# A change to a kernel

A Trainium2 kernel in raw Bass. Each change is traced through the code before it is run; then its result is given, and at the end why.

## The inputs

From the reference program:

~~~python
D_MODEL = 1024
BATCH = 1
SEQ = 1024
DEPTH = 2
GRID_W = 64
CTX_LEN = 256
HEAD_DIM = 64
EPS = 1e-6
A_HEADS = 8
A_KV_HEADS = 2
A_GROUP = A_HEADS // A_KV_HEADS
A_Q = A_HEADS * HEAD_DIM
A_KV = A_KV_HEADS * HEAD_DIM
A_IN = A_Q + 2 * A_KV
Q_BLOCK = 128
ROPE_THETA = 10000.0
ROPE_FREQS = HEAD_DIM // 4
B_GROUPS = 8
B_CH = 64
B_WIDTH = B_GROUPS * B_CH
CHUNK = 128
C_HEADS = 8
C_W = C_HEADS * HEAD_DIM
NA_MAX_ROWS = 8
NA_COLS = 16
D_CH = 512
CONV_W = 31
MIX_WIDTH = A_Q + B_WIDTH
EVEN_IN = A_IN + 2 * B_WIDTH
ODD_IN = 3 * C_W + 2 * D_CH
N_EVEN = (DEPTH + 1) // 2
N_ODD = DEPTH // 2
N_EXPERTS = 16
N_GROUPS = 4
EXPERTS_PER_GROUP = N_EXPERTS // N_GROUPS
TOPK_GROUPS = 1
TOP_K = 2
D_EXPERT = 512
MOE_BLOCK = 256
kernel_name = 'hybrid_flow_backbone'
~~~

The reference program's inputs, by name, type and shape:

~~~text
x: float32 [1, 1024, 1024]
c: float32 [1, 1024]
ctx: float32 [1, 256, 1024]
c_ctx: float32 [1024]
router_w: float32 [1024, 16]
router_b: float32 [16]
ada_w: float32 [2, 1024, 6144]
ada_b: float32 [2, 6144]
norm1_g: float32 [2, 1024]
norm2_g: float32 [2, 1024]
ev_w_in: float32 [1, 1024, 1792]
ev_w_out: float32 [1, 1024, 1024]
a_q_norm: float32 [1, 64]
a_k_norm: float32 [1, 64]
b_v_norm: float32 [1, 512]
b_ws: float32 [1, 8, 128, 128]
b_bs: float32 [1, 8, 128]
od_w_in: float32 [1, 1024, 2560]
od_w_out: float32 [1, 1024, 1024]
c_q_norm: float32 [1, 64]
c_k_norm: float32 [1, 64]
c_rpb: float32 [1, 8, 15, 31]
d_dw: float32 [1, 31, 512]
d_dw_b: float32 [1, 512]
d_ln_g: float32 [1, 512]
d_ln_b: float32 [1, 512]
moe_w_gate: float32 [2, 16, 1024, 512]
moe_w_up: float32 [2, 16, 1024, 512]
moe_w_down: float32 [2, 16, 512, 1024]
~~~

## The kernel

This version passes the check below. Parts that the changes do not touch are left out, as marked.

~~~python
from contextlib import ExitStack
import numpy as np
import concourse.bass as bass
from concourse import mybir
F32 = mybir.dt.float32
F32R = mybir.dt.float32r
I32 = mybir.dt.int32
ALU = mybir.AluOpType
ACT = mybir.ActivationFunctionType
AX = mybir.AxisListType
P = 128
D = 1024
KD = D // P
SEQ, CTX = 1024, 256
LT, CT = SEQ // P, CTX // P
NT = LT + CT
HD = 64
GRID_W = 64
# ... lines 19 to 25 left out
NE, NGRP, EPG = 16, 4, 4
# ... lines 27 to 36 left out
def bc(ap, dim, n):
    v = ap.unsqueeze(dim)
    shape = list(v.shape)
    shape[dim] = n
    return v.to_broadcast(shape)
# ... lines 42 to 48 left out
class Phase:
    def __init__(self, nc, name):
        self.nc, self.name, self.ctx, self.sems = nc, name, ExitStack(), []
# ... lines 52 to 59 left out
    def sb(self, name, shape, dt=F32):
        return self.ctx.enter_context(self.nc.sbuf_tensor(f"{self.name}_{name}", shape, dt))
    def alias(self, name, other, shape, dt=F32):
        at = self.nc.lookup_mloc(other).addr
        return self.nc.alloc_sbuf_tensor_at(f"{self.name}_{name}", shape, dt, offset=at)
    def ps(self, name, shape, dt=F32):
        return self.ctx.enter_context(self.nc.psum_tensor(f"{self.name}_{name}", shape, dt))
    def sem(self, name):
        self.sems.append(self.nc.alloc_semaphore(f"{self.name}_{name}"))
        return self.sems[-1]
# ... lines 70 to 95 stand in the diff
                          ).then_inc(self.w_in[u % self.RING], 16)
    def product(self, pe, s):
        for i in range(KD):
            u = s * KD + i
            pe.wait_ge(self.w_in[u % self.RING], 16 * (u // self.RING + 1))
            for n in range(4):
                mm = self.nc.tensor.matmul(self.acc[s][self.group(n), :], self.k.sT[:, i, :], self.w[u % self.RING][:, n * 512:(n + 1) * 512],
                                           start=(i == 0), stop=(i == KD - 1))
            mm.then_inc(self.w_used, 1)
    def add_bias(self, dve, s):
        if s == 0:
            dve.wait_ge(self.b_in, 64)
        dve.wait_ge(self.w_used, KD * (s + 1))
        for n in range(4):
            self.nc.vector.tensor_tensor(self.row[self.group(n), s, :], self.acc[s][self.group(n), :], self.bias[self.group(n), s, :],
                                         ALU.add).then_inc(self.row_ready, 1)
# ... lines 112 to 121 stand in the diff
        cT = ph.sb("cT", [P, KD, 2])
        c_in, silu_done = ph.sem("c_in"), ph.sem("silu_done")
        with nc.Block() as block:
            @block.sync
            def _(sp):
                for v, src in enumerate((c[0, :], c_ctx)):
                    sp.dma_start(cT[:, :, v], src.rearrange("(k p) -> p k", p=P),
                                 allow_slow_non_contiguous=True).then_inc(c_in, 16)
                part.load(sp)
            @block.scalar
            def _(act):
                part.load_bias(act)
                act.wait_ge(c_in, 32)
                nc.scalar.activation(k.sT[:, :, :], cT[:, :, :], ACT.Silu).then_inc(silu_done, 1)
                for i in range(len(weights.pieces) + 1):
                    if i < len(weights.pieces):
                        weights.load(act, i, i + 1)
                    if i:
# ... lines 140 to 157 stand in the diff
                    part.add_bias(dve, s)
class NormStage:
    def __init__(self, ph, k, l, tiles, src_of, two_streams):
# ... lines 161 to 189 left out
    def load(self, sp, i):
        if i >= 2:
            sp.wait_ge(self.pt_full, 2 * (i - 1))
        sp.dma_start(self.x[i % 2][:, :], self.src_of(self.tiles[i])).then_inc(self.x_in[i % 2], 16)
# ... lines 194 to 252 left out
    def product(self, out, i, w_hi, w_lo, cols):
        a, b = cols
        hi, lo = self.hi[i % 2], self.lo[i % 2]
        for c in range(KD):
            for n, (l, r) in enumerate(((hi, w_hi), (hi, w_lo), (lo, w_hi))):
                mm = self.nc.tensor.matmul(out, l[:, c, :], r[:, c, a:b], start=(c == 0 and n == 0),
                                           stop=(c == KD - 1 and n == 2))
        return mm
# ... lines 261 to 271 left out
    def __init__(self, ph, name, chunks, cols, src_of, raw=None, ring=2):
        self.RAW = ring
        self.nc, self.cols, self.src_of = ph.nc, cols, src_of
        self.half = cols // 2
# ... lines 276 to 281 left out
    def load(self, sp, a=0, b=None):
        for i, (c, h) in list(enumerate(self.pieces))[a:b]:
            if i >= self.RAW:
                sp.wait_ge(self.lo_done, i - self.RAW + 1)
            sp.dma_start(self.raw[i % self.RAW][:, :], self.src_of(c)[:, h * self.half:(h + 1) * self.half]
                         ).then_inc(self.raw_in[i % self.RAW], 16)
# ... lines 288 to 302 left out
def project_even(nc, k, w, q_norm, k_norm, v_norm, ws, bs, rope):
    with Phase(nc, "pe") as ph:
# ... lines 305 to 322 left out
        kT_hi = ph.sb("kT_hi", [P, 2, P], F32R)
# ... lines 324 to 334 left out
        S = {x: ph.sem(x) for x in (
            "small_in bs_in rope_ready ws_ready gemm_q gemm_kv gemm_u gemm_v sq_q stat_q rqk_done qn_done v_copied "
            "r1_done r2_done q_ready k_ready q_out0 q_out1 kT_full kT_hi kT_done u_done vz_done sqv_done statv_done rv_done "
            "vn_done mix_full m_ready m_out0 m_out1 chain_v chain_p").split()}
# ... lines 339 to 341 left out
        with nc.Block() as block:
            @block.sync
            def _(sp):
                ns.load_columns(sp)
                for i in range(NT):
                    ns.load(sp, i)
                for p in range(2):
                    sp.wait_ge(q_out[p], 16 * (NT // 2))
                    sp.wait_ge(m_out[p], 16 * (NT // 2))
# ... lines 351 to 377 left out
                        nc.scalar.activation(k.v0[:, tiles[j], :], ps_kv[:, 128:256], ACT.Copy).then_inc(S["v_copied"], 1)
# ... lines 379 to 512 left out
            def _(pe):
# ... lines 514 to 536 left out
                for j in range(NT):
# ... lines 538 to 550 left out
                    ns.product(ps_kv[:, 0:256], j, w.hi, w.lo, (512, 768)).then_inc(S["gemm_kv"], 1)
# ... lines 552 to 554 left out
                    ns.product(ps_u[:, :], j, w.hi, w.lo, (768, 1280)).then_inc(S["gemm_u"], 1)
                    if j:
                        pe.wait_ge(S["vz_done"], j)
                    ns.product(ps_v[:, :], j, w.hi, w.lo, (1280, 1792)).then_inc(S["gemm_v"], 1)
# ... lines 559 to 565 stand in the diff
    NQ = SEQ // QT
    with Phase(nc, "pc") as ph:
# ... lines 568 to 571 left out
        acc = [ph.sb(f"acc{q}", [P, CC, QT]) for q in range(NQ)]
# ... lines 573 to 583 left out
        S = {x: ph.sem('conv_' + x) for x in (
# ... lines 585 to 590 stand in the diff
            @block.sync
            def _(sp):
# ... lines 593 to 598 stand in the diff
                    sp.wait_ge(S["silu_done"], CC * (q + 1))
                    sp.dma_start(k.mT_d.rearrange("(c p) t -> p c t", p=P)[:, :, q * QT:(q + 1) * QT], acc[q][:, :, :]
                                 ).then_inc(S["stored"], 16)
                sp.wait_ge(S["stored"], 16 * NQ)
            @block.scalar
            def _(act):
                act.dma_start(taps_in[:, :], dw).then_inc(S["taps_in"], 16)
# ... lines 606 to 646 left out
                for q in range(NQ):
# ... lines 648 to 650 left out
# ... lines 651 to 657 stand in the diff
                ns.root(pool, 0)
                for i in range(LT):
# ... lines 660 to 662 left out
                    if i < PC:
# ... lines 664 to 669 stand in the diff
                EARLY = 6
                def convolve(q, a, b):
                    dve.wait_ge(S["yT_done"], min(4 * q + 5, LT))
                    for t in range(a, b):
                        for c in DVE_CHUNKS:
                            src = yT[:, c, q * QT + t:q * QT + t + QT]
# ... lines 676 to 728 left out
            def _(pe):
# ... lines 730 to 764 left out
                for q in range(NQ):
# ... lines 766 to 777 left out
                    total(ps_mu[:, :], acc[q], "mu_full")
                    pe.wait_ge(S["squared"], q + 1)
# ... lines 780 to 796 stand in the diff
        sq = ph.sb("sq", [P, 2 * BW])
        stat, r = ph.sb("stat", [P, 2 * H]), ph.sb("r", [P, 2 * H])
# ... lines 799 to 805 stand in the diff
            return 16 * (5 * (j // 2 + 1) if j < LT else 5 * (LT // 2) + 3)
        def first(j):
# ... lines 808 to 810 left out
        with nc.Block() as block:
            @block.sync
            def _(sp):
                ns.load_columns(sp)
                ns.load(sp, 0)
# ... lines 816 to 829 stand in the diff
# ... lines 830 to 834 left out
                    if i:
# ... lines 836 to 844 left out
                        if j >= 2:
                            act.wait_ge(head_out[j % 2], stored(j - 2))
                        nc.scalar.activation(v[j % 2][:, :], ps_v[:, :], ACT.Copy).then_inc(S["v_copied"], 1)
                        act.wait_ge(S["kT_full"], i)
                        nc.scalar.activation(k_hi[j % 2][:, :, :], ps_kT[:, :].rearrange("p (c t) -> p c t", c=4), ACT.Copy
                                             ).then_inc(S["kT_hi"], 1)
                        if j < LT:
# ... lines 852 to 890 stand in the diff
# ... lines 891 to 894 left out
                    if i:
# ... lines 896 to 900 left out
                        nc.gpsimd.tensor_tensor(r[:, h0:], stat[:, h0:], bc(k.mhalf[:, 0], 1, 2 * H - h0), ALU.pow
                                                ).then_inc(S["r_done"], 1)
                        pool.wait_ge(S["qk_done"], i)
# ... lines 904 to 918 stand in the diff
# ... lines 919 to 997 left out
        self.steps, self.first, self.last = [], {}, {}
# ... lines 999 to 1005 left out
        nt = len(self.tiles)
        for what in self.prepare(0):
# ... lines 1008 to 1021 left out
        for _, what in self.finish(nt - 1):
# ... lines 1023 to 1033 left out
    def finish(self, i):
        return [(1, ('normal', i)), (3, ('mixed', i)), (5, ('out', i, 0)), (8, ('out', i, 1)), (11, ('square', i)), (12, ('mean', i)),
                (13, ('norm', i)), (16, ('h', i, 0)), (16, ('h', i, 1)), (18, ('router', i))]
# ... lines 1037 to 1044 left out
    def event(self, what, *a):
        if what in ('q', 'max', 'shift', 'mixed', 'h'):
            b = self.next_bank
            self.banks[(what, *a)] = (b, self.uses[b])
            self.uses[b] += 1
            self.next_bank = 1 - b
        if what == 'drain':
            self.drains[a] = len(self.drains)
        self.events.append((what, *a))
def attend_even(nc, k, w_out):
    plan = EvenPlan()
    tiles, steps, nt = plan.tiles, plan.steps, len(plan.tiles)
# ... lines 1057 to 1068 left out
        gain, sums, total, aT = ph.sb("gain", [P, D]), ph.sb("sums", [P, 512]), ph.sb("total", [P, 512]), ph.sb("aT", [P, 512])
# ... lines 1070 to 1078 left out
        zero = ph.sb("zero", [P, D])
# ... lines 1080 to 1083 left out
        S = {n: ph.sem(n) for n in (
            "q_in m_in x_in rows_in rows_ready rw_in rw_hi_done rw_ready ones_ready copied scored exp_done valued drained q_hi q_lo max_done "
            "nmx_zero nmx_done shifted summed aT_ready a_hi a_lo m_hi g_full tmp_ready x_added x_stored sq_done ms_done rstd_done "
            "n_scaled h_ready h_stored h_hi router_full router_done zero_ready zeroed").split()}
# ... lines 1088 to 1420 left out
class OddPlan:
    def __init__(self):
        self.units = [(h, g) for h in range(8) for g in range(2)]
        self.steps, self.first, self.last = [], {}, {}
# ... lines 1425 to 1440 left out
        for s in range(2):
            self.event('scores', s)
        nu = len(self.units)
        for u in range(nu):
            for s in range(self.first[u], self.last[u] + 1):
# ... lines 1446 to 1453 stand in the diff
                    self.event('weights', s // 4)
                if s + 2 < len(self.steps):
# ... lines 1456 to 1461 stand in the diff
                (0, kt, 0 if kt < 7 else 1, min(kt - 1, 2) if kt < 4 else 4) for kt in range(2 * g, 2 * g + 6)]
# ... lines 1463 to 1467 left out
    def event(self, what, *a):
        if what in ('max', 'shift'):
            b = self.next_bank
            self.banks[(what, *a)] = (b, self.uses[b])
            self.uses[b] += 1
            self.next_bank = 1 - b
        self.events.append((what, *a))
# ... lines 1475 to 1481 stand in the diff
        vo = [ph.sb(f"vo{p}", [P, NT, 2, HD]) for p in range(2)]
        edge = [ph.sb(f"edge{p}", [P, 2, 10 * GRID_W]) for p in range(2)]
        edgeT = [ph.sb(f"edgeT{p}", [P, 2, 10 * GRID_W]) for p in range(2)]
        inner = [ph.sb(f"inner{p}", [P, 10 * GRID_W + CT * P]) for p in range(2)]
        innerT = [ph.sb(f"innerT{p}", [P, 10 * GRID_W]) for p in range(2)]
        sb = [ph.sb(f"sb{i}", [P, 512]) for i in range(2)]
# ... lines 1488 to 1491 left out
        sums, total = ph.sb("sums", [P, 2, 512]), ph.sb("total", [P, 2, 512])
# ... lines 1493 to 1496 left out
        S = {n: ph.sem(n) for n in ("filled filled_pool nmx_done shifted scored added exp_done valued drained inverted a_ready a_hi a_lo").split()}
        head_in = [ph.sem(f"head_in{p}") for p in range(2)]
        t_full = [ph.sem(f"t_full{i}") for i in range(2)]
        t_read = [ph.sem(f"t_read{i}") for i in range(2)]
        def full(eng, what, *x):
            b, n = plan.banks[(what, *x)]
            eng.wait_ge(t_full[b], n + 1)
            return ps_t[b], t_read[b]
        def emptied(eng, what, *x):
            b, n = plan.banks[(what, *x)]
            eng.wait_ge(t_read[b], n + 1)
        def head_ready(eng, h):
            eng.wait_ge(head_in[h % 2], 16 * LOADS * (h // 2 + 1))
# ... lines 1510 to 1519 stand in the diff
                        sp.wait_ge(S["valued"], plan.last[2 * (h - 2) + 1] + 1)
# ... lines 1521 to 1538 stand in the diff
                    act.dma_start(vo[h][:, :, h, :], k.v_d.rearrange("(t p) (h d) -> h p t d", p=P, d=HD)[h]).then_inc(head_in[h], 16)
# ... lines 1540 to 1576 left out
            def _(pool):
# ... lines 1578 to 1584 left out
                for ev in plan.events:
# ... lines 1586 to 1594 left out
                            load_w(i + w.RAW)
# ... lines 1596 to 1602 stand in the diff
                        nc.gpsimd.tensor_tensor(a[:, :], total[:, g, :], sums[:, g, :], ALU.mult).then_inc(S["a_ready"], 1)
                        pool.wait_ge(S["a_hi"], n)
                        c = slice(g * 512, (g + 1) * 512)
                        nc.gpsimd.tensor_tensor(k.a_lo[:, h // 2, c], a[:, :], as_f32(k.a_hi[:, h // 2, c]), ALU.subtract).then_inc(S["a_lo"], 1)
            @block.vector
            def _(dve):
                for p in range(2):
                    nc.vector.memset(as_f32(k1[p][HD:HD + 1, :]), 1.0).then_inc(S["filled"], 1)
# ... lines 1611 to 1623 left out
                for ev in plan.events:
# ... lines 1625 to 1649 left out
                    elif what == 'scores':
# ... lines 1651 to 1659 left out
                            dve.wait_ge(S["exp_done"], before + 1)
# ... lines 1661 to 1670 stand in the diff
# ... lines 1671 to 1740 left out
        S = {n: ph.sem(n) for n in (
            "rows_in rows_ready rw_in rw_hi_done rw_ready m_hi m_lo g_full tmp_ready x_added sq_done ms_done rstd_done n_scaled h_ready "
            "h_full h_hi h_lo router_full router_done").split()}
# ... lines 1744 to 1747 left out
                def load(i):
                    p = i % 2
                    if i >= 2:
                        sp.wait_ge(S["m_lo"], i - 1)
                        sp.wait_ge(x_out[p], 16 * (i // 2))
                        sp.wait_ge(S["n_scaled"], i - 1)
                    sp.dma_start(m[p][:, :, :], k.mT_d.rearrange("(c p) t -> p c t", p=P)[:, :, i * P:(i + 1) * P]).then_inc(m_in[p], 16)
                    sp.dma_start(x[p][:, :], k.stream_mid(i)).then_inc(x_in[p], 16)
# ... lines 1756 to 1901 left out
    def __init__(self, ph, w_gate, w_up, w_down):
        self.gate, self.up, self.down = w_gate, w_up, w_down
        self.gu = [ph.sb(f"gu{p}", [P, KD, 2 * F]) for p in range(2)]
        self.d = ph.sb("d", [P, KF, D])
        self.gu_in, self.d_in = [ph.sem(f"gu_in{p}") for p in range(2)], ph.sem("d_in")
# ... lines 1907 to 1913 left out
def route(nc, k, l, nt, raw, lower, count, token, ada_w, ada_b):
    with Phase(nc, f"ro{l}") as ph:
        aff, sel = ph.sb("aff", [P, nt, NE]), ph.sb("sel", [P, nt, NE])
        bias = ph.sb("bias", [P, NE])
# ... lines 1918 to 1921 left out
        zero = ph.sb("zero", [P, max_blocks(nt) + 1], I32)
# ... lines 1923 to 1929 left out
        before = ph.sb("before", [P, nt, NE])
# ... lines 1931 to 1937 left out
        consts_in, bias_in, aff_done, chain_v = ph.sem("consts_in"), ph.sem("bias_in"), ph.sem("aff_done"), ph.sem("chain_v")
# ... lines 1939 to 1945 stand in the diff
                sp.dma_start(bias[:, :], k.router_b.partition_broadcast(P)).then_inc(consts_in, 16)
# ... lines 1947 to 1950 left out
                if part:
                    part.load(sp)
# ... lines 1953 to 1959 stand in the diff
            @block.scalar
            def _(act):
                nc.scalar.activation(aff[:, :, :], k.logits[:, 0:nt, :], ACT.Sigmoid).then_inc(aff_done, 1)
                if part:
                    part.load_bias(act)
            @block.vector
            def _(dve):
# ... lines 1967 to 2025 left out
                step(tt(before[:, :, :], before[:, :, :], bc(cum[1][:, :], 1, nt), ALU.add))
                for j in range(2):
                    step(tt(cand[:, :, :], before[:, :, :], one[j][:, :, :], ALU.mult))
# ... lines 2029 to 2035 stand in the diff
                pe.wait_ge(both_ready, 1)
                pe.wait_ge(ones_ready, 1)
                b = both[:, :, :].rearrange("p t e -> p (t e)")
# ... lines 2039 to 2045 stand in the diff
                nc.gpsimd.memset(ones[:, :], 1.0).then_inc(ones_ready, 1)
                nc.gpsimd.memset(zero[:, :], 0).then_inc(zero_ready, 1)
                pool.wait_ge(zero_ready, 1)
                pool.dma_start(k.slot_d[l].rearrange("(p c) o -> p (c o)", p=P), zero[:, :]).then_inc(zeroed, 16)
# ... lines 2050 to 2056 left out
def experts(nc, k, l, raw, nt):
    most = max_blocks(nt)
    with Phase(nc, f"ex{l}") as ph:
# ... lines 2060 to 2063 left out
        at, nil = (ph.sb(x, [P, 1], I32) for x in ("at", "nil"))
# ... lines 2065 to 2073 left out
        S = {n: ph.sem(n) for n in "slots_in slots_float slots_full slots_ready at_ready x_in g_full gu_full silu_done h_ready h_full h_hi h_lo x_hi gu_hi_done gu_ready d_hi_done d_ready y_out".split()}
# ... lines 2075 to 2101 left out
        with nc.Block() as block:
# ... lines 2103 to 2163 left out
                def store(n):
                    for i in range(2):
                        act.wait_ge(y_read[i], n + 2)
                    act.dma_start(k.y_d.rearrange("(b p) d -> b p d", p=P)[bass.ds(within(n, most - 1), 1)].rearrange("b p d -> (b p) d"),
                                  y[:, :]).then_inc(S["y_out"], 16)
# ... lines 2169 to 2262 left out
            def _(pe):
# ... lines 2264 to 2272 left out
                def product(out, a_hi, a_lo, b_hi, b_lo, chunks, cols):
                    for c in range(chunks):
                        for j, (a, b) in enumerate(((a_hi, b_hi), (a_hi, b_lo), (a_lo, b_hi))):
                            mm = nc.tensor.matmul(out, a[:, c, :], b[:, c, cols], start=(c == 0 and j == 0),
                                                  stop=(c == chunks - 1 and j == 2))
                    return mm
# ... lines 2279 to 2313 left out
                def keep(e, p, n):
# ... lines 2315 to 2321 stand in the diff
        gate = ph.sb("gate", [P, nv, D])
        x = [ph.sb(f"x{p}", [P, D]) for p in range(2)]
        y = [[ph.sb(f"y{j}{p}", [P, D]) for p in range(2)] for j in range(2)]
        gate_in, chain_v = ph.sem("gate_in"), ph.sem("chain_v")
        x_in = [ph.sem(f"x_in{p}") for p in range(2)]
# ... lines 2327 to 2337 stand in the diff
                            sp.wait_ge(out[i % 2], 16 * (i // 2))
                        sp.dma_start(x[i % 2][:, :], k.x_d[i * P:(i + 1) * P, :]).then_inc(x_in[i % 2], 16)
                    if i:
                        j = i - 1
                        if j < nt:
# ... lines 2343 to 2358 stand in the diff
                    for j in range(2):
                        if i >= 2:
                            pool.wait_ge(done, i - 1)
                        pool.indirect_dma_start(y[j][i % 2][:, :], None, k.y_d,
                                                bass.IndirectOffsetOnAxis(k.dest[:, j, i:i + 1], 0)).then_inc(y_in[j][i % 2], 16)
            @block.vector
            def _(dve):
                step = chain(dve, chain_v)
                dve.wait_ge(gate_in, 16 * nv)
                for i in range(nt):
# ... lines 2369 to 2375 left out
                    dve.wait_ge(x_in[p], 16 * (i // 2 + 1))
# ... lines 2377 to 2382 stand in the diff
        'moe_w_gate', 'moe_w_up', 'moe_w_down']
# ... lines 2384 to 2395 left out
    skew = []
    for query, key in ((col, col + x - (P // 2 - 1)), (col + x - (P // 2 - 1), col)):
        first = np.clip(query - 8, 0, GRID_W - 16)
# ... lines 2399 to 2404 left out
def build(nc, t, out, stop=None):
    k = Kit()
    k.norm1_g, k.norm2_g, k.router_w, k.router_b = t['norm1_g'], t['norm2_g'], t['router_w'], t['router_b']
    def dram(name, shape, dt=F32):
        return nc.dram_tensor(name, shape, dt).ap()
# ... lines 2410 to 2416 left out
    k.spare_d = dram("spare_d", [1, D])
    k.slot_d = [dram(f"slot_d{l}", [(max_blocks(n) + 1) * P, 1], I32) for l, n in enumerate((NT, LT))]
    k.kh_d, k.kl_d = dram("kh_d", [BW, NT * P]), dram("kl_d", [BW, NT * P])
# ... lines 2420 to 2425 stand in the diff
    def stream_mid(tile):
        return k.x_d[tile * P:(tile + 1) * P, :]
    k.stream_in, k.stream_mid = stream_in, stream_mid
    with ExitStack() as ctx:
# ... lines 2430 to 2436 left out
            def _(sp):
                sp.dma_start(k.ident[:, :], t['k_ident']).then_inc(const_in, 16)
                sp.wait_ge(const_in, 16)
            @block.gpsimd
            def _(pool):
                nc.gpsimd.memset(k.mhalf[:, :], -0.5)
# ... lines 2443 to 2457 left out
        with ExitStack() as keep:
# ... lines 2459 to 2471 stand in the diff
            w = SplitWeights(ph, "w", KD, D, lambda i: t['od_w_out'][0][i * P:(i + 1) * P, :])
# ... lines 2473 to 2494 left out
~~~

## The check

Each version is built for the chip and then run in the instruction-level simulator with its race detector on. The run must end, and the outputs must be finite and agree with the reference within bounds. A version can fail by a data race, a semaphore race, a deadlock, NaN or inf, wrong values, a read of memory that it has not written, or a refusal by the build. The simulator fills memory that was never written with NaN and refuses most reads of bytes that still belong to an earlier tile.

## Change 1, to the kernel above

~~~diff
--- before.py
+++ after.py
@@ -70,26 +70,28 @@
 def as_f32(ap):
     return ap.bitcast(F32)
 class ModulationPart:
-    SETS, COLS = 3, 2 * D
-    def __init__(self, ph, k, l, ada_w, ada_b, ring):
+    COLS = 2 * D
+    def __init__(self, ph, k, l, ada_w, ada_b, ring, sets=(0, 1, 2)):
         nc = ph.nc
+        self.sets, self.units = sets, len(sets) * KD
         self.nc, self.k, self.l, self.ada_w, self.ada_b, self.RING = nc, k, l, ada_w, ada_b, ring
         self.w = [ph.sb(f"mod_w{i}", [P, self.COLS]) for i in range(ring)]
-        self.bias = ph.sb("mod_bias", [P, self.SETS, 512])
-        self.row = ph.sb("mod_row", [P, self.SETS, 512])
-        self.acc = [ph.ps(f"mod_acc{s}", [P, 512]) for s in range(self.SETS)]
+        self.bias = ph.sb("mod_bias", [P, len(sets), 512])
+        self.row = ph.sb("mod_row", [P, len(sets), 512])
+        self.acc = [ph.ps(f"mod_acc{s}", [P, 512]) for s in sets]
         self.b_in = ph.sem("mod_b_in")
         self.w_in = [ph.sem(f"mod_w_in{i}") for i in range(ring)]
         self.w_used, self.row_ready, self.stored = ph.sem("mod_w_used"), ph.sem("mod_row_ready"), ph.sem("mod_stored")
     def group(self, n):
         return slice(32 * n, 32 * n + 2)
     def load_bias(self, eng):
-        b = self.ada_b[self.l, :].rearrange("(s n c) -> n s c", s=self.SETS, n=4)
+        a, b = self.sets[0] * self.COLS, (self.sets[-1] + 1) * self.COLS
+        rows = self.ada_b[self.l, a:b].rearrange("(s n c) -> n s c", s=len(self.sets), n=4)
         for n in range(4):
-            eng.dma_start(self.bias[self.group(n), :, :], b[n].partition_broadcast(2)).then_inc(self.b_in, 16)
-    def load(self, eng):
-        for u in range(self.SETS * KD):
-            s, i = divmod(u, KD)
+            eng.dma_start(self.bias[self.group(n), :, :], rows[n].partition_broadcast(2)).then_inc(self.b_in, 16)
+    def load(self, eng, a=0, b=None):
+        for u in range(a, self.units if b is None else b):
+            s, i = self.sets[u // KD], u % KD
             if u >= self.RING:
                 eng.wait_ge(self.w_used, u - self.RING + 1)
             eng.dma_start(self.w[u % self.RING][:, :], self.ada_w[self.l, i * P:(i + 1) * P, s * self.COLS:(s + 1) * self.COLS]
@@ -112,10 +114,10 @@
     def store(self, eng, s):
         for n in range(4):
             eng.wait_ge(self.row_ready, 4 * s + n + 1)
-            c = s * self.COLS + n * 512
+            c = self.sets[s] * self.COLS + n * 512
             eng.dma_start(self.k.mod_d[self.l, :, c:c + 512], self.row[self.group(n), s, :]).then_inc(self.stored, 16)
     def finish(self, eng):
-        eng.wait_ge(self.stored, 16 * 4 * self.SETS)
+        eng.wait_ge(self.stored, 16 * 4 * len(self.sets))
 def modulation(nc, k, c, c_ctx, ada_w, ada_b, weights):
     with Phase(nc, "mod") as ph:
         part = ModulationPart(ph, k, 0, ada_w, ada_b, 4)
@@ -140,18 +142,18 @@
                         weights.round_hi(act, i - 1, i)
             @block.gpsimd
             def _(pool):
-                for s in range(part.SETS):
+                for s in range(len(part.sets)):
                     part.store(pool, s)
                 part.finish(pool)
             @block.tensor
             def _(pe):
                 pe.wait_ge(silu_done, 1)
-                for s in range(part.SETS):
+                for s in range(len(part.sets)):
                     part.product(pe, s)
             @block.vector
             def _(dve):
                 piece = 0
-                for s in range(part.SETS):
+                for s in range(len(part.sets)):
                     while piece < min(len(weights.pieces), 6 * (s + 1)):
                         weights.rest_lo(dve, piece, piece + 1)
                         piece += 1
@@ -559,7 +561,7 @@
                 finish(NT - 1)
 def conv_weights(ph, w_in):
     return SplitWeights(ph, "w", KD, 2 * BW, lambda i: w_in[i * P:(i + 1) * P, 3 * BW:5 * BW])
-def project_conv(nc, k, w, dw, dw_b, ln_g, ln_b):
+def project_conv(nc, k, w, dw, dw_b, ln_g, ln_b, rpbs, skews):
     CC = BW // P
     QT = 4 * P
     PC = 2
@@ -585,6 +587,11 @@
             "diag_ready eps_ready prod_full prod_done taps_in taps_full taps_ready cols_in mean_ready zero_ready gemm_a gemm_g sg_done y_ready yT_full yT_done conv_done "
             "mu_full centred squared var_full var_ready root_done normed silu_done stored").split()}
         ns.tile_used = S["gemm_g"]
+        PART = 8
+        bias_rows = [ph.sb(f"bias_rows{o}", [8 * 15, P]) for o in range(2)]
+        skew = [ph.sb(f"skew{i}", [8 * 15, PART, P]) for i in range(2)]
+        rows = [ph.sb(f"rows{i}", [8 * 15, PART, P]) for i in range(2)]
+        R = {x: ph.sem('rows_' + x) for x in ("zero", "bias_in", "skew_in", "made", "out")}
         DVE_CHUNKS = list(range(PC, CC))
         ND = len(DVE_CHUNKS)
         with nc.Block() as block:
@@ -593,6 +600,9 @@
                 ns.load_columns(sp)
                 ns.load(sp, 0)
                 ns.load(sp, 1)
+                sp.wait_ge(R["zero"], 2)
+                for o in range(2):
+                    sp.dma_start(bias_rows[o][:, P // 2 - 16:P // 2 + 15], rpbs[o].rearrange("h r c -> (h r) c")).then_inc(R["bias_in"], 16)
                 for i in range(2, LT):
                     ns.load(sp, i)
                 for q in range(NQ):
@@ -651,7 +661,27 @@
                     silu(q)
             @block.gpsimd
             def _(pool):
+                def load_skew(n):
+                    o, part = divmod(n, GRID_W // PART)
+                    pool.dma_start(skew[n % 2][:, :, :].rearrange("p c x -> p (c x)"),
+                                   skews[o, part * PART * P:(part + 1) * PART * P].partition_broadcast(8 * 15)).then_inc(R["skew_in"], 16)
+                def mask_rows(n):
+                    o, part = divmod(n, GRID_W // PART)
+                    pool.wait_ge(R["skew_in"], 16 * (n + 1))
+                    if n >= 2:
+                        pool.wait_ge(R["out"], 16 * (n - 1))
+                    nc.gpsimd.tensor_tensor(rows[n % 2][:, :, :], skew[n % 2][:, :, :], bc(bias_rows[o][:, :], 1, PART), ALU.add
+                                            ).then_inc(R["made"], 1)
+                    pool.wait_ge(R["made"], n + 1)
+                    pool.dma_start(k.rows_d[o].rearrange("h r c x -> (h r) c x")[:, part * PART:(part + 1) * PART, :], rows[n % 2][:, :, :]
+                                   ).then_inc(R["out"], 16)
+                    if n + 2 < 2 * GRID_W // PART:
+                        load_skew(n + 2)
                 nc.gpsimd.memset(mean_w[:, :], 1.0 / BW).then_inc(S["mean_ready"], 1)
+                for o in range(2):
+                    nc.gpsimd.memset(bias_rows[o][:, :], 0.0).then_inc(R["zero"], 1)
+                for n in range(2):
+                    load_skew(n)
                 nc.gpsimd.memset(eps[:, :], EPS).then_inc(S["eps_ready"], 1)
                 for a in (0, HALO + SEQ):
                     nc.gpsimd.memset(yT[:, :, a:a + HALO], 0.0).then_inc(S["zero_ready"], 1)
@@ -664,6 +694,10 @@
                         pool.wait_ge(S["taps_ready"], 1)
                         nc.gpsimd.tensor_tensor(diag[i][:, :, :], bc(k.ident[:, :], 1, CONV), bc(taps[:, i, :], 2, P), ALU.mult
                                                 ).then_inc(S["diag_ready"], 1)
+                pool.wait_ge(R["bias_in"], 32)
+                for n in range(2 * GRID_W // PART):
+                    mask_rows(n)
+                pool.wait_ge(R["out"], 16 * 2 * GRID_W // PART)
             @block.vector
             def _(dve):
                 step_count = [0]
@@ -780,17 +814,13 @@
                     if q:
                         pe.wait_ge(S["var_ready"], q)
                     total(ps_var[:, :], sq, "var_full")
-def project_odd(nc, k, w_in, q_norm, k_norm, rpbs, skews):
+def project_odd(nc, k, w_in, q_norm, k_norm):
     H = BW // HD
     with Phase(nc, "po") as ph:
         w = SplitWeights(ph, "w", KD, 3 * BW, lambda i: w_in[i * P:(i + 1) * P, 0:3 * BW])
         tiles = list(range(NT))
         ns = NormStage(ph, k, 1, tiles, k.stream_mid, True)
         gains = ph.sb("gains", [P, 2, HD])
-        bias_rows = [ph.sb(f"bias_rows{o}", [8 * 15, P]) for o in range(2)]
-        PART = 8
-        skew = [ph.sb(f"skew{i}", [8 * 15, PART, P]) for i in range(2)]
-        rows = [ph.sb(f"rows{i}", [8 * 15, PART, P]) for i in range(2)]
         q_hi, k_hi = ([ph.sb(f"{n}{i}", [P, 4, P], F32R) for i in range(2)] for n in ("q_hi", "k_hi"))
         q_lo, k_lo = ([ph.sb(f"{n}{i}", [P, 4, P], F32R) for i in range(2)] for n in ("q_lo", "k_lo"))
         v = [ph.sb(f"v{i}", [P, BW]) for i in range(2)]
@@ -799,7 +829,7 @@
         qk = ph.sb("qk", [P, 2 * BW])
         ps_q, ps_k, ps_v, ps_kT, ps_qT = (ph.ps(f"ps_{x}", [P, BW]) for x in ("q", "k", "v", "kT", "qT"))
         S = {x: ph.sem('head_' + x) for x in ("gains_in gemm_q gemm_k gemm_v sq_done sums_done stat_done r_done qk_done q_ready k_ready "
-                                    "v_copied rows_zero rows_in skew_in rows_made rows_out kT_full kT_hi kT_done qT_full qT_hi qT_done").split()}
+                                    "v_copied tables_out kT_full kT_hi kT_done qT_full qT_hi qT_done").split()}
         ns.tile_used = S["gemm_v"]
         head_out = [ph.sem(f"head_out{i}") for i in range(2)]
         def stored(j):
@@ -816,14 +846,33 @@
                 ns.load(sp, 1)
                 for n, src in enumerate((q_norm, k_norm)):
                     sp.dma_start(gains[:, n, :], src.partition_broadcast(P)).then_inc(S["gains_in"], 16)
-                sp.wait_ge(S["rows_zero"], 2)
-                for o in range(2):
-                    sp.dma_start(bias_rows[o][:, P // 2 - 16:P // 2 + 15], rpbs[o].rearrange("h r c -> (h r) c")).then_inc(S["rows_in"], 16)
+                def tables(h):
+                    for o in range(2):
+                        for half in range(2):
+                            s = slice(half * GRID_W, (half + 1) * GRID_W)
+                            for dst, r0, n in ((k.inner_d[o, h, s, :], (3, 4)[o], 8), (k.edge_d[o, h, s, 0, :], (5, 1)[o] - half, 10),
+                                               (k.edge_d[o, h, s, 1, :], (1, 5)[o] - half, 10)):
+                                ap = bass.AP(k.rows_d.tensor, ((o * 8 + h) * 15 + r0) * GRID_W * P + P // 2 - 1,
+                                             [[P - 1, GRID_W], [GRID_W * P, n], [1, GRID_W]])
+                                sp.dma_start(dst.rearrange("p (s c) -> p s c", s=n), ap).then_inc(S["tables_out"], 16)
                 w.load(sp)
                 for i in range(2, NT):
                     ns.load(sp, i)
+                    tables(i - 2)
+                sp.wait_ge(S["tables_out"], 16 * 12 * 8)
             @block.scalar
             def _(act):
+                def store_heads(j):
+                    p, t = j % 2, slice(j * P, (j + 1) * P)
+                    act.wait_ge(S["kT_done"], j + 1)
+                    parts = [(k.kh_d, k_hi), (k.kl_d, k_lo)]
+                    if j < LT:
+                        act.wait_ge(S["qT_done"], j + 1)
+                        parts += [(k.qh_d, q_hi), (k.ql_d, q_lo)]
+                    for dst, src in parts:
+                        act.dma_start(dst[:, t].rearrange("(c p) t -> p c t", p=P), as_f32(src[p][:, :, :])).then_inc(head_out[p], 16)
+                    act.wait_ge(S["v_copied"], j + 1)
+                    act.dma_start(k.v_d[t, :], v[p][:, :]).then_inc(head_out[p], 16)
                 ns.square(act, 0)
                 for i in range(NT + 1):
                     if i < NT:
@@ -852,39 +901,13 @@
                             act.wait_ge(S["qT_full"], i)
                             nc.scalar.activation(q_hi[j % 2][:, :, :], ps_qT[:, :].rearrange("p (c t) -> p c t", c=4), ACT.Copy,
                                                  scale=HD ** -0.5).then_inc(S["qT_hi"], 1)
+                        if j:
+                            store_heads(j - 1)
+                store_heads(NT - 1)
+                for p in range(2):
+                    act.wait_ge(head_out[p], stored(NT - 2 + p))
             @block.gpsimd
             def _(pool):
-                def store_heads(j):
-                    p, t = j % 2, slice(j * P, (j + 1) * P)
-                    pool.wait_ge(S["kT_done"], j + 1)
-                    parts = [(k.kh_d, k_hi), (k.kl_d, k_lo)]
-                    if j < LT:
-                        pool.wait_ge(S["qT_done"], j + 1)
-                        parts += [(k.qh_d, q_hi), (k.ql_d, q_lo)]
-                    for dst, src in parts:
-                        pool.dma_start(dst[:, t].rearrange("(c p) t -> p c t", p=P), as_f32(src[p][:, :, :])).then_inc(head_out[p], 16)
-                    pool.wait_ge(S["v_copied"], j + 1)
-                    pool.dma_start(k.v_d[t, :], v[p][:, :]).then_inc(head_out[p], 16)
-                def load_skew(n):
-                    o, part = divmod(n, GRID_W // PART)
-                    pool.dma_start(skew[n % 2][:, :, :].rearrange("p c x -> p (c x)"),
-                                   skews[o, part * PART * P:(part + 1) * PART * P].partition_broadcast(8 * 15)).then_inc(S["skew_in"], 16)
-                def mask_rows(n):
-                    o, part = divmod(n, GRID_W // PART)
-                    pool.wait_ge(S["rows_in"], 32)
-                    pool.wait_ge(S["skew_in"], 16 * (n + 1))
-                    if n >= 2:
-                        pool.wait_ge(S["rows_out"], 16 * (n - 1))
-                    nc.gpsimd.tensor_tensor(rows[n % 2][:, :, :], skew[n % 2][:, :, :], bc(bias_rows[o][:, :], 1, PART), ALU.add
-                                            ).then_inc(S["rows_made"], 1)
-                    pool.wait_ge(S["rows_made"], n + 1)
-                    pool.dma_start(k.rows_d[o].rearrange("h r c x -> (h r) c x")[:, part * PART:(part + 1) * PART, :], rows[n % 2][:, :, :]
-                                   ).then_inc(S["rows_out"], 16)
-                    if n + 1 < 2 * GRID_W // PART:
-                        load_skew(n + 1)
-                for o in range(2):
-                    nc.gpsimd.memset(bias_rows[o][:, :], 0.0).then_inc(S["rows_zero"], 1)
-                load_skew(0)
                 ns.root(pool, 0)
                 pool.wait_ge(S["gains_in"], 32)
                 for i in range(NT + 1):
@@ -904,15 +927,6 @@
                         if j < LT:
                             nc.gpsimd.tensor_tensor(per_head(qk[:, 0:BW]), per_head(qk[:, 0:BW]), bc(gains[:, 0, :], 1, H),
                                                     ALU.mult).then_inc(S["q_ready"], 1)
-                        if j:
-                            store_heads(j - 1)
-                            for n in (2 * j - 2, 2 * j - 1):
-                                if n < 2 * GRID_W // PART:
-                                    mask_rows(n)
-                store_heads(NT - 1)
-                pool.wait_ge(S["rows_out"], 16 * 2 * GRID_W // PART)
-                for p in range(2):
-                    pool.wait_ge(head_out[p], stored(NT - 2 + p))
             @block.vector
             def _(dve):
                 ns.prepare_columns(dve)
@@ -1446,8 +1460,11 @@
                 at = s - self.first[u]
                 if u + 1 < nu and at < 4:
                     self.event('max', u + 1, at)
-                if at == 2 and u and self.units[u - 1][0] % 2:
-                    self.event('normal', u - 1)
+                if u and self.units[u - 1][0] % 2:
+                    if 2 <= at < 6:
+                        self.event('invert', u - 1, at - 2)
+                    if at == 6:
+                        self.event('normal', u - 1)
                 if u + 1 < nu and at == 6:
                     self.event('shift', u + 1)
                 if s % 4 == 3 and s // 4 < 16:
@@ -1456,6 +1473,8 @@
                     self.event('scores', s + 2)
                 self.event('values', s)
             self.event('drain', u)
+        for c in range(4):
+            self.event('invert', nu - 1, c)
         self.event('normal', nu - 1)
     def local(self, g):
         return [(0, kt, max(kt - 2, 0) if kt > 3 else 0, min(kt + 3, 4)) if g == 0 else
@@ -1475,7 +1494,7 @@
 def attend_odd(nc, k, w):
     plan = OddPlan()
     units, steps = plan.units, plan.steps
-    LOADS = 19
+    LOADS = 13
     with Phase(nc, "at1") as ph:
         kb, k1 = ([ph.sb(f"{n}{p}", [P, NT * P], F32R) for p in range(2)] for n in ("kb", "k1"))
         qb, qr = ([ph.sb(f"{n}{p}", [P, SEQ], F32R) for p in range(2)] for n in ("qb", "qr"))
@@ -1510,10 +1529,12 @@
         with nc.Block() as block:
             @block.sync
             def _(sp):
-                def rows(dst, o, h, r0, n):
-                    ap = bass.AP(k.rows_d.tensor, ((o * 8 + h) * 15 + r0) * GRID_W * P + P // 2 - 1,
-                                 [[P - 1, GRID_W], [GRID_W * P, n], [1, GRID_W]])
-                    sp.dma_start(dst.rearrange("p (s c) -> p s c", s=n), ap).then_inc(head_in[h % 2], 16)
+                def tables(h, o, edges, inners, first):
+                    p = h % 2
+                    for half in range(2):
+                        s, a = slice(half * GRID_W, (half + 1) * GRID_W), (first + half) * GRID_W
+                        sp.dma_start(inners[p][s, a:a + 8 * GRID_W], k.inner_d[o, h, s, :]).then_inc(head_in[p], 16)
+                    sp.dma_start(edges[p][:, :, :], k.edge_d[o, h]).then_inc(head_in[p], 16)
                 for h in range(8):
                     p = h % 2
                     if h >= 2:
@@ -1521,18 +1542,10 @@
                     r = slice(h * HD, (h + 1) * HD)
                     for dst, src in ((qb[p][0:HD, :], k.qh_d), (qb[p][HD:P, :], k.qh_d), (kb[p][0:HD, :], k.kh_d), (kb[p][HD:P, :], k.kl_d)):
                         sp.dma_start(as_f32(dst), src[r, :]).then_inc(head_in[p], 16)
-                    for half in range(2):
-                        s = slice(half * GRID_W, (half + 1) * GRID_W)
-                        rows(inner[p][s, half * GRID_W:(half + 8) * GRID_W], 0, h, 3, 8)
-                        for g, r0 in enumerate((5, 1)):
-                            rows(edge[p][s, g, :], 0, h, r0 - half, 10)
+                    tables(h, 0, edge, inner, 0)
                     sp.dma_start(as_f32(qr[p][0:HD, :]), k.ql_d[r, :]).then_inc(head_in[p], 16)
                     sp.dma_start(as_f32(k1[p][0:HD, :]), k.kh_d[r, :]).then_inc(head_in[p], 16)
-                    for half in range(2):
-                        s = slice(half * GRID_W, (half + 1) * GRID_W)
-                        rows(innerT[p][s, (half + 1) * GRID_W:(half + 9) * GRID_W], 1, h, 4, 8)
-                        for g, r0 in enumerate((1, 5)):
-                            rows(edgeT[p][s, g, :], 1, h, r0 - half, 10)
+                    tables(h, 1, edgeT, innerT, 1)
             @block.scalar
             def _(act):
                 for h in range(2):
@@ -1596,7 +1609,7 @@
                     elif what == 'normal':
                         h, g = units[i]
                         n = h // 2 * 2 + g + 1
-                        pool.wait_ge(S["inverted"], n)
+                        pool.wait_ge(S["inverted"], 4 * n)
                         if n > 1:
                             pool.wait_ge(S["a_lo"], n - 1)
                             pool.wait_ge(S["a_hi"], n - 1)
@@ -1661,10 +1674,10 @@
                         dve.wait_ge(S["scored"], s + 1)
                         nc.vector.tensor_tensor(sb[(m - 1) % 2][:, 0:n], ps_s[s % 2][:, 0:n], tab[:, slot * GRID_W:slot * GRID_W + n], ALU.add
                                                 ).then_inc(S["added"], 1)
-                    elif what == 'normal':
-                        h, g = units[i]
+                    elif what == 'invert':
+                        (h, g), c = units[i], slice(ev[2] * P, (ev[2] + 1) * P)
                         dve.wait_ge(S["drained"], i + 1)
-                        nc.vector.reciprocal(sums[:, g, :], sums[:, g, :]).then_inc(S["inverted"], 1)
+                        nc.vector.reciprocal(sums[:, g, c], sums[:, g, c]).then_inc(S["inverted"], 1)
             @block.tensor
             def _(pe):
                 def bank(what, *x):
@@ -1939,7 +1952,7 @@
         both_ready, sums_full, dest_ready = ph.sem("both_ready"), ph.sem("sums_full"), ph.sem("dest_ready")
         zero_ready, zeroed, scattered = ph.sem("zero_ready"), ph.sem("zeroed"), ph.sem("scattered")
         ones_ready = ph.sem("ones_ready")
-        part = ModulationPart(ph, k, 1, ada_w, ada_b, 8) if l == 0 else None
+        part = ModulationPart(ph, k, 1, ada_w, ada_b, 8, (0,)) if l == 0 else None
         with nc.Block() as block:
             @block.sync
             def _(sp):
@@ -1953,7 +1966,7 @@
                 raw.load_d(sp, 0)
                 raw.load_gu(sp, 1, 1)
                 if part:
-                    for s in range(part.SETS):
+                    for s in range(len(part.sets)):
                         part.store(sp, s)
                     part.finish(sp)
                 sp.wait_ge(consts_in, 64)
@@ -2029,7 +2042,7 @@
                     step(red(dest[:, j], cand[:, :, :], AX.X, ALU.add))
                 nc.vector.tensor_copy(k.dest[:, :, 0:nt], dest[:, :, :]).then_inc(dest_ready, 1)
                 if part:
-                    for s in range(part.SETS):
+                    for s in range(len(part.sets)):
                         part.add_bias(dve, s)
             @block.tensor
             def _(pe):
@@ -2039,7 +2052,7 @@
                 nc.tensor.matmul(ps_before[:, :], low[:, :], b, start=True, stop=True)
                 nc.tensor.matmul(ps_total[:, :], ones[:, :], b, start=True, stop=True).then_inc(sums_full, 1)
                 if part:
-                    for s in range(part.SETS):
+                    for s in range(len(part.sets)):
                         part.product(pe, s)
             @block.gpsimd
             def _(pool):
@@ -2315,7 +2328,7 @@
                     total[0] = one(e, p, n)
                 for_experts(pe, keep)
                 lower(total[0] - 1, NE - 1)
-def combine(nc, k, l, nt, w=None):
+def combine(nc, k, l, nt, w=None, ada=None):
     last = nt == LT
     with Phase(nc, f"co{l}") as ph:
         nv = 1 if last else 2
@@ -2327,11 +2340,13 @@
         y_in = [[ph.sem(f"y_in{j}{p}") for p in range(2)] for j in range(2)]
         out = [ph.sem(f"out{p}") for p in range(2)]
         done = ph.sem("done")
+        part = ModulationPart(ph, k, 1, *ada, 6, (1, 2)) if ada else None
         with nc.Block() as block:
             @block.sync
             def _(sp):
                 for v in range(nv):
                     sp.dma_start(gate[:, v, :], k.mod_d[l, v, G2 * D:(G2 + 1) * D].partition_broadcast(P)).then_inc(gate_in, 16)
+                placed = 0
                 for i in range(nt + 2):
                     if i < nt:
                         if i >= 2:
@@ -2343,16 +2358,31 @@
                             sp.wait_ge(done, j + 1)
                             dst = k.out[0, j * P:(j + 1) * P, :] if last else k.x_d[j * P:(j + 1) * P, :]
                             sp.dma_start(dst, x[j % 2][:, :]).then_inc(out[j % 2], 16)
+                    if part:
+                        some = 2 * (i + 1) if i < nt else part.units
+                        part.load(sp, placed, min(some, part.units))
+                        placed = min(some, part.units)
                 for p in range(2):
                     sp.wait_ge(out[p], 16 * (nt // 2))
             @block.scalar
             def _(act):
+                if part:
+                    part.load_bias(act)
                 if w is not None:
                     for i in range(len(w.pieces)):
                         w.load(act, i, i + 1)
                         if i:
                             w.round_hi(act, i - 1, i)
                     w.round_hi(act, len(w.pieces) - 1)
+                if part:
+                    for s in range(len(part.sets)):
+                        part.store(act, s)
+                    part.finish(act)
+            @block.tensor
+            def _(pe):
+                if part:
+                    for s in range(len(part.sets)):
+                        part.product(pe, s)
             @block.gpsimd
             def _(pool):
                 for i in range(nt):
@@ -2377,6 +2407,9 @@
                     nc.vector.tensor_tensor(x[p][:, :], x[p][:, :], b, ALU.add).then_inc(done, 1)
                     if w is not None and 2 * i < len(w.pieces):
                         w.rest_lo(dve, 2 * i, 2 * i + 2)
+                if part:
+                    for s in range(len(part.sets)):
+                        part.add_bias(dve, s)
 _INS = ['x', 'c', 'ctx', 'c_ctx', 'router_w', 'router_b', 'ada_w', 'ada_b', 'norm1_g', 'norm2_g',
         'ev_w_in', 'ev_w_out', 'a_q_norm', 'a_k_norm', 'b_v_norm', 'b_ws', 'b_bs',
         'od_w_in', 'od_w_out', 'c_q_norm', 'c_k_norm', 'c_rpb', 'd_dw', 'd_dw_b', 'd_ln_g', 'd_ln_b',
@@ -2420,6 +2453,7 @@
     k.qh_d, k.ql_d = dram("qh_d", [BW, SEQ]), dram("ql_d", [BW, SEQ])
     k.v_d = dram("v_d", [NT * P, BW])
     k.rows_d = dram("rows_d", [2, 8, 15, GRID_W, P])
+    k.edge_d, k.inner_d = dram("edge_d", [2, 8, P, 2, 10 * GRID_W]), dram("inner_d", [2, 8, P, 8 * GRID_W])
     k.out = out
     def stream_in(tile):
         return t['x'][0, tile * P:(tile + 1) * P, :] if tile < LT else t['ctx'][0, (tile - LT) * P:(tile - LT + 1) * P, :]
@@ -2459,13 +2493,14 @@
             moe(nc, k, keep, 0, t, NT)
             with Phase(nc, "cw") as ph:
                 w = conv_weights(ph, t['od_w_in'][0])
-                combine(nc, k, 0, NT, w)
+                combine(nc, k, 0, NT, w, (t['ada_w'], t['ada_b']))
                 if stop == 'moe0':
                     return k
-                project_conv(nc, k, w, t['d_dw'][0], t['d_dw_b'][0], t['d_ln_g'][0], t['d_ln_b'][0])
+                project_conv(nc, k, w, t['d_dw'][0], t['d_dw_b'][0], t['d_ln_g'][0], t['d_ln_b'][0],
+                             (t['c_rpb'][0], t['k_rpb_back'][0]), t['k_skew'])
         if stop == 'conv':
             return k
-        project_odd(nc, k, t['od_w_in'][0], t['c_q_norm'][0], t['c_k_norm'][0], (t['c_rpb'][0], t['k_rpb_back'][0]), t['k_skew'])
+        project_odd(nc, k, t['od_w_in'][0], t['c_q_norm'][0], t['c_k_norm'][0])
         if stop == 'po':
             return k
         with Phase(nc, "ow") as ph:
~~~

### Trace

1. The hunks, in order.
 - `ModulationPart`: `SETS` becomes `sets`; bias, row, acc, load, store and finish are resized.
 - `modulation`: loops use `len(part.sets)`.
 - `project_conv`: takes `rpbs, skews`; adds bias_rows, skew, rows, semaphores R, two sync DMAs, and pool skew/mask work.
 - `project_odd`: loses that work; sync gains `tables(h)` into edge_d/inner_d with `tables_out`; `store_heads` moves from pool to act.
 - `OddPlan`: four `invert` events, `normal` moves to at 6, and there is a tail after the loop.
 - `attend_odd`: LOADS 19 to 13, tables read as dense blocks, `inverted` counted by 4, reciprocal by 128 columns.
 - `route`: part with sets (0,).
 - `combine`: part with sets (1, 2), ring 6, and a tensor block.
 - `build`: edge_d, inner_d, and arguments.

2. ModulationPart indices. With sets (1,2), `a,b` is 2048 and 6144, so the bias view is [4, 2, 512] and matches `bias[group, :, :]`. Unit u=0 maps to set 1, i=0; u=8 to set 2, i=0; u=15 to set 2, i=7. `product` uses position s, so acc[0] and acc[1]. The store column is 2048 at first and 4096+1536 at last. `finish` waits 128, from 8 DMAs. With sets (0,), there are 8 units on a ring of 8, so no slot is reused, and `finish` waits 64. Together the two parts cover columns 0 to 6143 of row 1. The phases in between are experts and `combine`, and `combine` reads `k.mod_d[l, v, G2 * D...]` with l=0, so no reader meets a missing set there.

3. Can combine block? Sync places units 0,1 at i=0, then 4,5 at i=2. At i=3 unit 6 waits `w_used` 1, which PE raises after unit 0, and PE waits only on `w_in`. At i=7 units 14,15 wait 9 and 10. At i=8, `some`=18 is clipped to 16, so the range is empty; at i=10 and 11 it is empty too. `w_in[u % 6]` has one load in flight per slot: unit 6 is issued only after PE used unit 0, so the count 16*(u//6+1) is exact. DVE ends with b_in 64 (act issues those first) and w_used 8 and 16. Act's stores wait on row_ready after its weight work, which depends on DVE `rest_lo`, placed before add_bias. There is no cycle. New SBUF is 48 KiB of mod_w plus 8 KiB, beside gate 8, x 8, y 16 and split weights near 64; the persistent share is not printed. PSUM takes two banks. `k.sT` comes from the first modulation phase and was already read in `route`.

4. Conv rows, first trips. Pool zeroes both bias_rows (`zero` 2), and sync waits 2 before writing columns 48 to 78 (31 values). Pool waits `bias_in` 32 before its `mask_rows` loop, so both contents are in place. Sync's wait depends only on pool's first instructions, which wait for nothing printed. At n=0, rows[0] is written, `made` 1 is waited, out is issued, then load_skew(2) overwrites skew[0], whose reader has finished. At n=2, `out` 16 frees rows[0]. At n=15, o=1, part 7, `out` 224 is waited and no load follows. The final wait is 256 = 16*16. GpSimd's tensor_tensor has SBUF operands only.

5. Can skew_in be met by the wrong load? load_skew(0) and load_skew(1) are now both in flight on one semaphore, and `wait_ge(R["skew_in"], 16)` means the first landed. Formerly one skew load was outstanding at a time. The Trainium skill's DMA page says such a wait may pass from a mixture of engine completions, and prescribes a semaphore for each in-flight slot. On silicon this is a real weakness. What the checker makes of it needs evidence. The old `rows_out` wait is the same form: at n=2 it asks for 16 with out(0) and out(1) both issued from pool and neither awaited; at n=3 it asks for 32 just after out(2). That kernel passed with those waits under the detector, on the same issuing queue. This makes a report on skew_in less likely but does not exclude one. The suspicion stays open as the main risk.

6. Tables. For h there are 2*2*3 = 12 DMAs; h runs 0 to 7 through i = 2 to 9; the final wait is 16*96 = 1536, the printed `16 * 12 * 8`. Offsets: o=0 inner r0=3, edge 5-half and 1-half; o=1 inner 4, edge 1-half and 5-half, equal to the removed `rows` calls. The largest row is 5+10=15, inside 15. rows_d is complete because pool awaited 256 in conv. The DRAM destinations are disjoint, and each last dimension is 64 contiguous floats.

7. Loads in attend_odd. Per head: 4 + (2+1) + 1 + 1 + (2+1) + 1 for vo = 13. Columns: o=0 writes inner from half*64; o=1 from (1+half)*64, 512 long, as before. Edge fills [P,2,640] in one piece. The slot-reuse wait on `valued` stays ahead of them.

8. store_heads on act. At i=2 (j=1), act stores tile 0 after issuing tile 1's copies. At i=3 (j=2), act first waits `head_out[0]` at stored(0)=80, whose five DMAs it issued at i=2. At i=10 (j=9) it stores tile 8, then tile 9, and waits 368 on each parity: 5*4+3 DMAs times 16. Its `kT_done` and `qT_done` waits for tile j-1 need act's `kT_hi` and `qT_hi` for j-1, issued one trip earlier; the DVE side is left out. v has an explicit `v_copied` wait. Sources are float32 views, so HWDGE performs no cast.

9. What did pool lose? Its `kT_done`, `qT_done`, `v_copied` and `head_out` waits went, with those of the rows work. The buffer it rewrites, r, was read by DVE before `qk_done`, which pool waits as `qk_done, i` each trip; qk is touched after that wait. So r is still protected by the retained line.

10. Invert events. Local lists have 6 key tiles, plus CT=2 gives 8 steps, so at runs 0 to 7 and at 6 exists. Unit (1,0) is inverted during (1,1) at 2 to 5, then normal at 6; pool waits 4, then 8 for (1,1). The tail gives n=8 and 32 inversions. DVE waits `drained` i+1 each time, and slices 0:128 to 384:512 cover sums[:, g]. Unit (2,0)'s drain comes later than both events. Extra event fields already exist for `max`. The drain's own wait and the other engines' event branches are left out.

11. Space in conv: bias_rows 1 KiB, skew 8 KiB and rows 8 KiB add 17 KiB, moved from `project_odd`. Printed buffers there (acc 16, split weights near 64, yT near 16) leave room, but the total cannot be formed.

12. Weighing. Counts, offsets, orders and coverage close on printed lines. The riskiest new access is mask_rows reading skew[n % 2] with a second load in flight; the line that closes it is `pool.wait_ge(R["skew_in"], 16 * (n + 1))`, provided the check takes loads of one queue in order, as the old rows_out waits suggest. If it does not, a semaphore race appears there first. The forecast is a pass with that reservation.

Verdict before the run: it passes the check (chance of passing: 69 in 100).

### Result

The version failed with a semaphore race.

~~~text
SemaphoreRace: Pool (I-10992) waits for semaphore $145 pc_rows_skew_in >= 16, which can be met by Pool (I-10943) (incremented it to 16) and also by Pool (I-10944) (incremented it to 32): on hardware the wait may pass after either.
~~~

## Trying a fix

Step 5 found it: `pc_rows_skew_in >= 16` is the wait of `mask_rows(0)`; I-10943 and I-10944 are `load_skew(0)` and `load_skew(1)`, which the new prologue puts in flight together. `R["out"]` likewise counts two stores in flight. Each gets one semaphore per slot.

~~~diff
--- before.py
+++ after.py
@@ -592,5 +592,5 @@
         skew = [ph.sb(f"skew{i}", [8 * 15, PART, P]) for i in range(2)]
         rows = [ph.sb(f"rows{i}", [8 * 15, PART, P]) for i in range(2)]
-        R = {x: ph.sem('rows_' + x) for x in ("zero", "bias_in", "skew_in", "made", "out")}
+        R = {x: ph.sem('rows_' + x) for x in ("zero", "bias_in", "skew_in0", "skew_in1", "made", "out0", "out1")}
         DVE_CHUNKS = list(range(PC, CC))
         ND = len(DVE_CHUNKS)
@@ -665,15 +665,15 @@
                     o, part = divmod(n, GRID_W // PART)
                     pool.dma_start(skew[n % 2][:, :, :].rearrange("p c x -> p (c x)"),
-                                   skews[o, part * PART * P:(part + 1) * PART * P].partition_broadcast(8 * 15)).then_inc(R["skew_in"], 16)
+                                   skews[o, part * PART * P:(part + 1) * PART * P].partition_broadcast(8 * 15)).then_inc(R[f"skew_in{n % 2}"], 16)
                 def mask_rows(n):
                     o, part = divmod(n, GRID_W // PART)
-                    pool.wait_ge(R["skew_in"], 16 * (n + 1))
+                    pool.wait_ge(R[f"skew_in{n % 2}"], 16 * (n // 2 + 1))
                     if n >= 2:
-                        pool.wait_ge(R["out"], 16 * (n - 1))
+                        pool.wait_ge(R[f"out{n % 2}"], 16 * (n // 2))
                     nc.gpsimd.tensor_tensor(rows[n % 2][:, :, :], skew[n % 2][:, :, :], bc(bias_rows[o][:, :], 1, PART), ALU.add
                                             ).then_inc(R["made"], 1)
                     pool.wait_ge(R["made"], n + 1)
                     pool.dma_start(k.rows_d[o].rearrange("h r c x -> (h r) c x")[:, part * PART:(part + 1) * PART, :], rows[n % 2][:, :, :]
-                                   ).then_inc(R["out"], 16)
+                                   ).then_inc(R[f"out{n % 2}"], 16)
                     if n + 2 < 2 * GRID_W // PART:
                         load_skew(n + 2)
@@ -698,5 +698,6 @@
                 for n in range(2 * GRID_W // PART):
                     mask_rows(n)
-                pool.wait_ge(R["out"], 16 * 2 * GRID_W // PART)
+                for p in range(2):
+                    pool.wait_ge(R[f"out{p}"], 16 * GRID_W // PART)
             @block.vector
             def _(dve):
~~~

`load_skew(n + 2)` is issued only after `mask_rows(n)` has waited for its slot, so every skew wait counts all the increments issued on its semaphore. The store waits are exact too, and each parity ends at 128 after eight stores. Two more semaphores are needed. The larger risk is a fault in a later phase that this stop hid: the moved `store_heads`, the tables or the left-out drain waits. Chance of passing: 81 in 100.

The patched version passed the check.

The run confirms the split of `skew_in` and `out` together; neither alone was tested, and the patched version was not run on a chip. The patch cures the fault and gives up no overlap: two skew loads still run ahead, and the new waits, together with those of the trip before, ask for the same loads and stores. The split of `out` is not proven needed by a run. The awaited `load_skew(n)` is issued after store n - 2, so on a chip that store has landed before the `out` wait is tested. Store n - 1 is ordered neither after that wait nor after store n - 2, but by then the wait is already met without it. The hidden later fault did not appear.

## Why change 1 failed

A wait for at least a count of DMA increments, unless the landings that the waiter already knows of meet it, races with an uncounted DMA increment that is ordered neither after the wait nor after the counted increments; engines finish independently, as the Trainium skill's page "DMA: Bandwidth & Descriptors" states. Before the change, `load_skew(n + 1)` followed the wait of trip n, so one load was outstanding. A chip could add stale skew bytes, though the pool work between preloads and first wait may often hide this (not run).

The trace in hindsight. Step 5 found the right wait and the right rule, then discounted both. It took the old `rows_out` wait as evidence about counts of one issuing queue, and step 12 rested the pass on that. It never checked what protected the old wait.

In the passing kernel `load_skew(n + 1)` was issued after the store of trip n, and the next `mask_rows` waited for that load first. By the skill's DMA page all 16 engines post for SWDGE, and each increment lands only after that engine's earlier writes. Load 1 was issued after store 0 and awaited before store 1 was issued, so the increments of store 1 came after those of store 0, the ones that `rows_out` >= 16 counted at n=2. Load 2, issued after store 1, was awaited before that wait too, so step 5's "neither awaited" is false: both stores were awaited through the loads. That this is why the checker stayed silent is likely, not shown. The changed prologue issues load 1 right after load 0 with no wait between them, and both before the first `skew_in` wait, so the two cases are not of "the same form".

To carry over. When a change deepens a prefetch from one outstanding DMA to two, check that each slot in flight has its own semaphore, or that each wait counts every increment in flight on its semaphore, or that some other wait orders the later increments after the wait or after the counted ones, or that the landings that the waiter already knows of meet the wait. Before using an older shared wait as evidence that the checker accepts the form, find the other wait that ordered its increments.
